# Splitting the batch loads between the SP and Pool DMA queues in the length-masked softmax, with full-width prefetch of the first six batches

A Trainium2 kernel in Tile, reviewed for correctness before it was run.

## The reference

~~~python
import numpy as np
def setup_inputs():
    batch, heads, seq_q, seq_k = 16, 8, 256, 256
    return {
        "x": np.random.randn(batch, heads, seq_q, seq_k).astype(np.float32),
        "lengths": np.random.randint(seq_k // 2, seq_k, size=batch).astype(np.int32),
    }
def reference(x: np.ndarray, lengths: np.ndarray) -> np.ndarray:
    batch, heads, seq_q, seq_k = x.shape
    result = np.zeros_like(x)
    for b in range(batch):
        length = lengths[b]
        masked = x[b, :, :, :length].copy()
        masked = masked - np.max(masked, axis=-1, keepdims=True)
        exp_masked = np.exp(masked)
        result[b, :, :, :length] = exp_masked / np.sum(exp_masked, axis=-1, keepdims=True)
    return result.astype(np.float32)
import numpy as _np_drawn
_drawn = setup_inputs
def setup_inputs():
    _np_drawn.random.seed(256373062)
    return _drawn()
~~~

## The kernel before

This version passed the check below.

~~~python
from contextlib import ExitStack
import concourse.bass as bass
import concourse.tile as tile
from concourse import bass_utils, mybir
from concourse._compat import with_exitstack
F32 = mybir.dt.float32
BF16 = mybir.dt.bfloat16
I32 = mybir.dt.int32
ALU = mybir.AluOpType
EXP = mybir.ActivationFunctionType.Exp
SP = mybir.EngineType.SP
DVE = mybir.EngineType.DVE
ACT = mybir.EngineType.Activation
@with_exitstack
def kernel_body(
    ctx: ExitStack,
    tc: tile.TileContext,
    x: bass.AP,
    lengths: bass.AP,
    out: bass.AP,
):
    nc = tc.nc
    P = nc.NUM_PARTITIONS
    batch, heads, seq_q, seq_k = x.shape
    rows = heads * seq_q
    assert rows % P == 0
    nt = rows // P
    half = nt // 2
    x_f = x.rearrange("b h q k -> b (h q) k").rearrange("b (p t) k -> b p t k", p=P)
    out_f = out.rearrange("b h q k -> b (h q) k").rearrange("b (p t) k -> b p t k", p=P)
    slots = min(12, batch)
    ahead = min(6, batch)
    widths = [160, 168, 176, 184, 192, 200, 208]
    low = widths[0]
    mid = seq_k // 2
    pool = ctx.enter_context(tc.tile_pool(name="all", bufs=1))
    psum = ctx.enter_context(tc.tile_pool(name="psum", bufs=1, space=bass.MemoryType.PSUM))
    xt = pool.tile([P, slots, nt, seq_k], F32, name="xt")
    word64 = pool.tile([1, batch], mybir.dt.int64, name="word64")
    word = word64.bitcast(I32)
    len_b = pool.tile([1, batch], BF16, name="len_b")
    ones = pool.tile([1, P], BF16, name="ones")
    len_f = psum.tile([P, batch], F32, name="len_f")
    len_s = pool.tile([P, batch], F32, name="len_s")
    iota_i = pool.tile([P, seq_k], I32, name="iota_i")
    iota_h = pool.tile([P, seq_k], F32, name="iota_h")
    cap = pool.tile([P, 4, seq_k], F32, name="cap")
    row_sum = pool.tile([P, batch, nt], F32, name="row_sum")
    inv_sum = pool.tile([P, batch, nt], F32, name="inv_sum")
    warm = pool.tile([P, 1], F32, name="warm")
    with tc.tile_critical(no_gpsimd_drain=True):
        sem = lambda n: ctx.enter_context(nc.semaphore(n))
        s_word = sem("s_word")
        s_ones = sem("s_ones")
        s_lenb = sem("s_lenb")
        s_lenf = sem("s_lenf")
        s_ld = [sem(f"s_ld{b}") for b in range(batch)]
        early = batch - slots
        s_st = [sem(f"s_st{b}") for b in range(early)] + [sem("s_st")] * slots
        s_iota = sem("s_iota")
        s_fill = sem("s_fill")
        s_v = sem("s_v")
        s_min = sem("s_min")
        s_exp = sem("s_exp")
        s_out = sem("s_out")
        def length(engine, b):
            return nc.values_load(
                word[0:1, 2 * b : 2 * b + 1],
                engines=[engine],
                skip_runtime_bounds_check_because="compared with constants, never an address",
            )
        def narrow(b, w):
            nc.sync.dma_start(
                out=xt[:, b % slots, :, :w], in_=x_f[b, :, :, :w]
            ).then_inc(s_ld[b], 16)
        def pick(v, b, ws):
            if len(ws) == 1:
                narrow(b, ws[0])
                return
            m = (len(ws) - 1) // 2
            with nc.sync.If(v <= ws[m]):
                pick(v, b, ws[: m + 1])
            with nc.sync.Else():
                pick(v, b, ws[m + 1 :])
        narrow(0, seq_k)
        nc.scalar.dma_start(out=word64, in_=lengths[None, :]).then_inc(s_word, 16)
        nc.sync.wait_ge(s_word, 16)
        for b in range(1, ahead):
            nc.sync.wait_ge(s_fill, b)
            pick(length(SP, b), b, [low, seq_k])
        for b in range(batch):
            nc.sync.wait_ge(s_out, b + 1)
            nc.sync.dma_start(out=out_f[b], in_=xt[:, b % slots]).then_inc(s_st[b], 16)
            n = b + ahead
            if n < batch:
                if n < slots:
                    nc.sync.wait_ge(s_fill, n)
                else:
                    nc.sync.wait_ge(s_st[n - slots], 16)
                pick(length(SP, n), n, widths + [seq_k])
        nc.sync.wait_ge(s_st[-1], 16 * slots)
        nc.gpsimd.memset(ones, 1.0).then_inc(s_ones, 1)
        nc.gpsimd.iota(
            iota_i, pattern=[[1, seq_k]], base=0, channel_multiplier=0
        ).then_inc(s_iota, 1)
        for b in range(1, slots):
            nc.gpsimd.memset(xt[:, b, :, low:], 0.0).then_inc(s_fill, 1)
        nc.tensor.wait_ge(s_ones, 1)
        nc.tensor.wait_ge(s_lenb, 1)
        nc.tensor.matmul(len_f, lhsT=ones, rhs=len_b, start=True, stop=True).then_inc(s_lenf, 1)
        v = 0
        def step(ins):
            nonlocal v
            v += 1
            ins.then_inc(s_v, 1)
        nc.vector.wait_ge(s_iota, 1)
        step(nc.vector.tensor_scalar(out=iota_h, in0=iota_i, scalar1=0.5, scalar2=None, op0=ALU.add))
        nc.vector.wait_ge(s_word, 16)
        nc.vector.tensor_copy(out=len_b, in_=word[:, ::2]).then_inc(s_lenb, 1)
        nc.vector.wait_ge(s_lenf, 1)
        step(nc.vector.tensor_copy(out=len_s, in_=len_f))
        nc.vector.wait_ge(s_v, v)
        def make_cap(b):
            step(
                nc.vector.tensor_scalar(
                    out=cap[:, b % 4, :],
                    in0=iota_h,
                    scalar1=len_s[:, b : b + 1],
                    scalar2=-1.0e30,
                    op0=ALU.subtract,
                    op1=ALU.mult,
                )
            )
            return v
        cap_at = {b: make_cap(b) for b in range(2)}
        def clip(b, lo, hi):
            t = xt[:, b % slots]
            return nc.vector.tensor_tensor(
                out=t[:, :, lo:hi],
                in0=t[:, :, lo:hi],
                in1=cap[:, b % 4, None, lo:hi].to_broadcast([P, nt, hi - lo]),
                op=ALU.min,
            )
        def mask(b):
            if b + 1 < batch and b + 1 not in cap_at:
                cap_at[b + 1] = make_cap(b + 1)
            v_len = length(DVE, b)
            nc.vector.wait_ge(s_v, cap_at[b])
            nc.vector.wait_ge(s_ld[b], 16)
            with nc.vector.If(v_len < mid):
                clip(b, 0, mid)
            clip(b, mid, seq_k).then_inc(s_min, 1)
        mask(0)
        for b in range(batch):
            if b + 1 < batch:
                mask(b + 1)
            t = xt[:, b % slots]
            for h in range(2):
                s = slice(h * half, (h + 1) * half)
                nc.vector.wait_ge(s_exp, 2 * b + h + 1)
                step(nc.vector.reciprocal(out=inv_sum[:, b, s], in_=row_sum[:, b, s]))
                nc.vector.wait_ge(s_v, v)
                ins = nc.vector.tensor_tensor(
                    out=t[:, s, :],
                    in0=t[:, s, :],
                    in1=inv_sum[:, b, s, None].to_broadcast([P, half, seq_k]),
                    op=ALU.mult,
                )
            ins.then_inc(s_out, 1)
        nc.scalar.activation(out=warm, in_=nc.const_aps.tensor(0.0, (P, 1), F32), func=EXP)
        for first, last in ((0, slots), (slots, batch)):
            with nc.Fori(first, last, 1, engines=[ACT]) as i:
                nc.scalar.wait_ge(s_min, i + 1)
                slot = i - first
                for j in range(nt):
                    e = xt[:, bass.ds(slot, 1), j, :]
                    ins = nc.scalar.activation(
                        out=e,
                        in_=e,
                        func=EXP,
                        accum_out=row_sum[:, bass.ds(i, 1), j],
                    )
                    if (j + 1) % half == 0:
                        ins.then_inc(s_exp, 1)
_INS = ['x', 'lengths']
_OUTS = [((16, 8, 256, 256), 'float32')]
def kernel(**inputs):
    import numpy as _np
    import concourse.bacc as _bacc
    import concourse.tile as _tile
    from concourse import mybir as _mybir
    from concourse.bass_utils import run_bass_kernel_spmd as _run
    nc = _bacc.Bacc("TRN2", target_bir_lowering=False, num_devices=1)
    arrays, args = {}, []
    for name in _INS:
        a = _np.ascontiguousarray(inputs[name])
        if a.dtype.kind in "iu":
            a = a.astype(_np.int64)
        arrays[f"in_{name}_dram"] = a
        args.append(nc.dram_tensor(f"in_{name}_dram", a.shape, _mybir.dt.from_np(a.dtype), kind="ExternalInput").ap())
    for i, (shape, dtype) in enumerate(_OUTS):
        dt = _mybir.dt.from_np(_np.dtype(dtype))
        args.append(nc.dram_tensor(f"out_{i}_dram", shape, dt, kind="ExternalOutput").ap())
    with _tile.TileContext(nc) as tc:
        kernel_body(tc, *args)
    r = _run(nc, [arrays], core_ids=[0])
    got = tuple(r.results[0][f"out_{i}_dram"] for i in range(len(_OUTS)))
    return got[0]
~~~

## The change

The change takes the width-selection tree for loads off the SP engine, so that narrow loads no longer queue behind stores and the waits before them. The first six batches are loaded at full width at once, without waiting for the lengths or for zero fill. From batch 6 on, Pool reads the length and issues the narrow load when 208 columns or fewer suffice, and SP issues the full 256-column load otherwise. Only slots 6 to 11 still need their tails zeroed, because slots 0 to 5 are now filled completely by their first load.

~~~diff
--- before.py
+++ after.py
@@ -10,8 +10,9 @@
 EXP = mybir.ActivationFunctionType.Exp
 SP = mybir.EngineType.SP
 DVE = mybir.EngineType.DVE
 ACT = mybir.EngineType.Activation
+POOL = mybir.EngineType.Pool
 @with_exitstack
 def kernel_body(
     ctx: ExitStack,
     tc: tile.TileContext,
@@ -68,44 +69,52 @@
                 word[0:1, 2 * b : 2 * b + 1],
                 engines=[engine],
                 skip_runtime_bounds_check_because="compared with constants, never an address",
             )
-        def narrow(b, w):
-            nc.sync.dma_start(
+        def narrow(engine, b, w):
+            engine.dma_start(
                 out=xt[:, b % slots, :, :w], in_=x_f[b, :, :, :w]
             ).then_inc(s_ld[b], 16)
         def pick(v, b, ws):
             if len(ws) == 1:
-                narrow(b, ws[0])
+                if ws[0] < seq_k:
+                    narrow(nc.gpsimd, b, ws[0])
                 return
             m = (len(ws) - 1) // 2
-            with nc.sync.If(v <= ws[m]):
+            with nc.gpsimd.If(v <= ws[m]):
                 pick(v, b, ws[: m + 1])
-            with nc.sync.Else():
+            with nc.gpsimd.Else():
                 pick(v, b, ws[m + 1 :])
-        narrow(0, seq_k)
+        narrow(nc.sync, 0, seq_k)
         nc.scalar.dma_start(out=word64, in_=lengths[None, :]).then_inc(s_word, 16)
+        for b in range(1, ahead):
+            narrow(nc.sync, b, seq_k)
         nc.sync.wait_ge(s_word, 16)
-        for b in range(1, ahead):
-            nc.sync.wait_ge(s_fill, b)
-            pick(length(SP, b), b, [low, seq_k])
         for b in range(batch):
             nc.sync.wait_ge(s_out, b + 1)
             nc.sync.dma_start(out=out_f[b], in_=xt[:, b % slots]).then_inc(s_st[b], 16)
             n = b + ahead
             if n < batch:
-                if n < slots:
-                    nc.sync.wait_ge(s_fill, n)
-                else:
+                if n >= slots:
                     nc.sync.wait_ge(s_st[n - slots], 16)
-                pick(length(SP, n), n, widths + [seq_k])
+                v = length(SP, n)
+                with nc.sync.If(v > widths[-1]):
+                    narrow(nc.sync, n, seq_k)
         nc.sync.wait_ge(s_st[-1], 16 * slots)
         nc.gpsimd.memset(ones, 1.0).then_inc(s_ones, 1)
         nc.gpsimd.iota(
             iota_i, pattern=[[1, seq_k]], base=0, channel_multiplier=0
         ).then_inc(s_iota, 1)
-        for b in range(1, slots):
+        for b in range(ahead, slots):
             nc.gpsimd.memset(xt[:, b, :, low:], 0.0).then_inc(s_fill, 1)
+        nc.gpsimd.wait_ge(s_word, 16)
+        for n in range(ahead, batch):
+            if n < slots:
+                nc.gpsimd.wait_ge(s_fill, n - ahead + 1)
+            else:
+                nc.gpsimd.wait_ge(s_st[n - slots], 16)
+            v = length(POOL, n)
+            pick(v, n, widths + [seq_k])
         nc.tensor.wait_ge(s_ones, 1)
         nc.tensor.wait_ge(s_lenb, 1)
         nc.tensor.matmul(len_f, lhsT=ones, rhs=len_b, start=True, stop=True).then_inc(s_lenf, 1)
         v = 0
~~~

## The check

The check is the build for the chip, then a run in the instruction-level simulator with its race detector on. The run must end, and the outputs must be finite and agree with the reference within bounds. The ways it can end:

A. it passes
B. a data race: two accesses to the same memory (SBUF, PSUM or DRAM) that nothing orders, a PSUM bank conflict among them
C. a semaphore race: a wait that different increments can meet, or an increment or clear that is not ordered with a wait and can change what the wait sees
D. deadlock or hang: instructions wait on each other for ever, whether the build finds the cycle, the simulator stops, or the run times out
E. NaN or inf turns up in an output or on the way
F. wrong values: finite, but they differ from the reference by more than the check allows
G. a read of memory that was never written or still holds another tile's data, or an access out of bounds
H. the build refuses the kernel: no space, an operand or instruction that the hardware rules do not allow, or a check of the builder such as low-precision accumulation
I. the chip stops the program with an error

## The review, before the run

The sizes are `batch` = 16, `slots` = 12, `ahead` = 6, `nt` = 16 and `early` = 4.

**First use of slots 6 to 11 (highest risk).** Two engines now write these slots before any compute does. Pool zeroes them with `nc.gpsimd.memset(xt[:, b, :, low:], 0.0).then_inc(s_fill, 1)`, covering columns 160 to 255. Then exactly one load arrives.

- Pool's narrow load is guarded by `nc.gpsimd.wait_ge(s_fill, n - ahead + 1)`. The counts are 1 to 6 against six increments, so it is ordered.
- SP's full load is guarded only by `if n >= slots:` and its `s_st` wait. For n = 6 to 11 the old `nc.sync.wait_ge(s_fill, n)` is gone, and nothing on SP waits on `s_fill` any more.

An indirect order would have to come through `nc.sync.wait_ge(s_out, b + 1)` with b = n − 6. For n = 6, `s_out` ≥ 1 rests on `s_ld[0]`, `s_ld[1]`, `s_word`, `s_iota`, `s_lenf`, `s_min` and `s_exp`. The Pool signals among its causes are `s_ones` and `s_iota`, both issued before the memsets.

For n = 7 to 10, the chain adds only `s_ld[2]` to `s_ld[5]`, all from SP loads. For n = 11 it reaches `s_ld[6]`, which, if Pool issued that load, carries only `s_fill` ≥ 1 and so not the completion of the memset of slot 11.

The memset of columns 160:256 and the SP write of columns 0:256 in the same slot are therefore unordered whenever `lengths[n]` > 208. By time the memset probably ends first: it covers 16 × 96 = 1536 elements per partition, while `s_out` needs a whole batch processed. The values would then be right, but no semaphore says so.

**Is that branch taken?** Lengths are uniform on 128 to 255, so 47 of 128 values exceed 208, about 0.37. At least one of batches 6 to 10 takes it with probability 1 − 0.633^5 ≈ 0.90, and with batch 11 about 0.94. The seed is fixed, but its draws are not visible in the code.

**Slot reuse, n = 12 to 15.** Both loaders wait on `s_st[n - slots]` ≥ 16, and entries 0 to 3 are separate semaphores. ACT's reads and DVE's writes reach that store through `s_exp` and `s_out`. This is safe.

**`s_ld[n]` with two possible incrementers.** SP loads for `v > widths[-1]`. Pool's tree ends in leaf 208 for v ≤ 208 and an empty leaf for 256. Exactly one load runs per batch, giving 16 against a wait of 16.

**Slots 0 to 5.** They are loaded whole by `narrow(nc.sync, b, seq_k)`, and the memsets now start at `ahead`. There is no conflict and no unwritten tail.

**Uninitialised reads.** A narrow load is at least 160 wide over a zeroed tail. Reused slots hold finite old outputs. `clip(b, mid, seq_k)` masks columns from 128, and lengths are never below 128.

**Deadlock.** SP's load of batch 6 needs `s_out` ≥ 1, which needs only batches 0 and 1. Pool's load of batch 12 needs store 0. `mask(6)` is reached after batch 4. No cycle was found. The final `s_st` count is 12 × 16 = 192, as waited.

**Register and Python names.** `v` is reused for lengths but reset by `v = 0` before `step`. Both SP and Pool wait on `s_word` before `length`.

**Build.** `xt` takes 192 KiB per partition and the total is about 200.4 KiB, unchanged and under the roughly 208 KiB usable. Pool DMAs make 16 × 128 = 2048 row pieces each, 128 per engine. The empty `Else` and `no_gpsimd_drain=True` with Pool DMAs are small build risks.

**Numerics.** The cap, exp and reciprocal code is untouched.

**Least trusted place:** `if n >= slots:` in SP's loop, where the fill wait for n = 6 to 11 disappeared while SP still loads those slots at full width.

A 0.11, B 0.78, C 0.03, D 0.02, E 0.005, F 0.01, G 0.01, H 0.03, I 0.005.

Forecast: B.

## The result

The version failed with a data race.

~~~text
RaceCondition: Single-core race (core 0)
WRITE(xt_61) without proper synchronization with prior op WRITE(xt_61) which is Pool instruction #9, but this WRITE is only synchronized with Pool instructions through #7. The current op is SDMA packets on HWDGE queue of SP (qSPDynamicHW) engines 0,1,2,3,4,5,6,7,8,9,10,11,12,13,14,15 (#8 on engine 0).
Prior Instruction I-203 :  PL Memset out=[dt.float32@xt_61_set+28832:[[49152, 128], [256, 16], [1, 96]]] mode=Const constant=0  update:S[s_fill]++1
Current Instruction I-100 :  SP DMACopy out=[dt.float32@xt_61_set+28672:[[49152, 128], [1, 4096]]] in=[dt.float32@in_x_dram_set+3670016:[[4096, 128], [1, 4096]]] queue=qSPDynamicHW mode=Copy oob_is_err=True cce_op=AluOpType.bypass single_packet=False ant_dge_precooked=True  update:S[s_ld7]+=16
~~~

## The repair

A later version passed the same check. Against the failing version:

~~~diff
--- before.py
+++ after.py
@@ -94,7 +94,9 @@
             nc.sync.dma_start(out=out_f[b], in_=xt[:, b % slots]).then_inc(s_st[b], 16)
             n = b + ahead
             if n < batch:
-                if n >= slots:
+                if n < slots:
+                    nc.sync.wait_ge(s_fill, n - ahead + 1)
+                else:
                     nc.sync.wait_ge(s_st[n - slots], 16)
                 v = length(SP, n)
                 with nc.sync.If(v > widths[-1]):
~~~

## Why

**The fault.** Slots 6 to 11 each receive two writes before any compute. Pool zeroes the tail with `nc.gpsimd.memset(xt[:, b, :, low:], 0.0).then_inc(s_fill, 1)`. Then either Pool loads a narrow width or SP loads all 256 columns.

The old SP loop ran `nc.sync.wait_ge(s_fill, n)` before picking a width, so every load of these slots came after the fill. The change moved that wait to Pool, rebased to `n - ahead + 1`. Of the old fill and store waits before its loads SP kept only the one under `if n >= slots:`, yet it still issues `narrow(nc.sync, n, seq_k)` under `nc.sync.If(v > widths[-1])`. For n = 6 to 11, no SP instruction waits on `s_fill`.

**Reading the message.** One slot holds 16 × 256 = 4096 elements per partition.

- The DMA's destination offset 28672 is 7 × 4096, which is slot 7. Its source offset 3670016 is 7 × 524288, which is batch 7, and it updates `s_ld7`.
- The memset's offset 28832 is 28672 + 160, which is column `low` of slot 7, with 16 rows of 96 elements.

The pair is therefore Pool's fill of slot 7 and SP's full load at n = 7, overlapping in columns 160 to 255.

**"Only synchronized … through #7".** In code order Pool runs the `ones` memset, the iota, the fill of slot 6 and the fill of slot 7. The last is #9 by its offset. If the numbers step by one, slot 6's fill is #8 and the iota is #7.

That fits the route from Pool to SP. SP waits for `s_out` ≥ 2, which rests on DVE's work, which waited on `s_iota` and, through the matmul's `s_lenf`, on the earlier `s_ones`. The loads that DVE waits for by then, `s_ld[0]` to `s_ld[2]`, were issued by SP and carry nothing from the fills.

**The repair.** It adds `nc.sync.wait_ge(s_fill, n - ahead + 1)` under `if n < slots:` and leaves the `s_st` wait as the `else`. For n = 7 the wait is for 2, and the second increment is slot 7's fill. For n = 6 to 11 the waits are for 1 to 6 against six increments.

This is a cure. The wait makes SP's load start after the fill it would collide with, and the same line covers all six slots. It stands before the `If`, so SP waits on either branch. That cannot block for ever, because the fills precede every wait in Pool's stream. The repair changes nothing else, so the split between SP and Pool, the prefetch of slots 0 to 5 and Pool's width tree do not cause the race by themselves.

**Not settled.** The report names one pair only. Slot 6's load comes earlier in SP's loop and lacks the same wait. That it was not reported suggests `lengths[6]` was at most 208, but the value is not shown. Whether slots 8 to 11 would also have been reported is not shown. Nor is it shown whether the failing run's values were wrong.

## On a chip

It could do harm: the Trainium skill's "Trainium Architecture — The Big Picture" says that engines run in parallel, synchronise only through semaphores, and that unsynchronised access to the same memory is a real hazard. If the fill landed after the load and before the compute, columns 160 up to the length would hold 0 instead of the input, giving finite wrong probabilities. By the code, the fill is issued early and the load waits for at least one whole batch of output, so the harmful order looks unlikely, but no chip run is shown.

## The review in hindsight

The review was right in both letter and place. The deciding step was to ask, for each of the two engines that now load a slot, which wait orders it after the fill: "nothing on SP waits on `s_fill` any more".

It then tested the remaining hope, an indirect order through `s_out`, by listing the Pool signals behind it. For n = 6 to 10 it found only `s_ones` and `s_iota`, "both issued before the memsets", and for n = 11 at most `s_fill` ≥ 1 besides. The tool's "only synchronized with Pool instructions through #7" agrees with that.

It also kept apart the likely timing, which favours the fill, and the missing order, and so did not move to wrong values or a pass. It could not know which batch exceeded 208. Its estimate that one of batches 6 to 10 would was borne out by n = 7. No real flaw shows in the steps that the run tests.

## What to carry to other kernels

When loads of one buffer are divided between two issuing engines, list every earlier writer and reader of that buffer and check, for each issuing engine, which wait orders its load after that access; a wait moved to one engine does not by itself order the other. Do this for each branch, since here only the full-width branch lost its wait. Follow any indirect chain to the exact instruction whose completion it carries: a signal from earlier in the same engine's stream, such as the iota's here, says nothing about later memsets.
